# A change to a kernel

A Trainium2 kernel in raw Bass. Each change is traced through the code before it is run; then its result is given, and at the end why.

## The inputs

From the reference program:

~~~python
D_MODEL = 1024
BATCH = 1
SEQ = 1024
DEPTH = 1
CHUNK = 64
Q_BLOCK = 128
N_MIXERS = 3
SB_HEADS = 16
SB_HEAD_DIM = D_MODEL // SB_HEADS
CONV_WIDTH = 3
ML_HEADS = 8
ML_QK_DIM = D_MODEL // (2 * ML_HEADS)
ML_V_DIM = D_MODEL // ML_HEADS
ML_QK_WIDTH = ML_HEADS * ML_QK_DIM
ML_IN_WIDTH = 2 * ML_QK_WIDTH + 2 * D_MODEL + 2 * ML_HEADS
D_FF = ((8 * D_MODEL + 3 * 256 - 1) // (3 * 256)) * 256
N_SB = (DEPTH + 2) // N_MIXERS
N_GC = (DEPTH + 1) // N_MIXERS
N_ML = DEPTH // N_MIXERS
RMS_EPS = 1e-6
kernel_name = "hybrid_stickbreak_conv_mlstm_encoder"
_drawn_inputs = setup_inputs
def setup_inputs(seed: int = 0) -> dict:
    key = jax.random.key(seed)
    ks = jax.random.split(key, 20)
    f32 = jnp.float32
    def dense(k, shape):
        return jax.random.normal(k, shape, f32) * (shape[-2] ** -0.5)
    def gain(k):
        return 1.0 + 0.05 * jax.random.normal(k, (DEPTH, D_MODEL), f32)
    return {
        "x": jax.random.normal(ks[0], (BATCH, SEQ, D_MODEL), f32),
        "ln_mix_pre": gain(ks[1]),
        "ln_mix_post": gain(ks[2]),
        "ln_ffn_pre": gain(ks[3]),
        "ln_ffn_post": gain(ks[4]),
        "sb_w_qkv": dense(ks[5], (N_SB, D_MODEL, 3 * D_MODEL)),
        "sb_w_o": dense(ks[6], (N_SB, D_MODEL, D_MODEL)),
        "gc_w_in": dense(ks[7], (N_GC, D_MODEL, 3 * D_MODEL)),
        "gc_conv_w": jax.random.normal(ks[8], (N_GC, CONV_WIDTH, D_MODEL), f32) * (CONV_WIDTH ** -0.5),
        "gc_conv_b": 0.02 * jax.random.normal(ks[9], (N_GC, D_MODEL), f32),
        "gc_w_out": dense(ks[10], (N_GC, D_MODEL, D_MODEL)),
        "ml_w_in": dense(ks[11], (N_ML, D_MODEL, ML_IN_WIDTH)),
        "ml_b_i": 0.1 * jax.random.normal(ks[12], (N_ML, ML_HEADS), f32),
        "ml_b_f": 3.0 + 0.5 * jax.random.normal(ks[13], (N_ML, ML_HEADS), f32),
        "ml_w_out": dense(ks[14], (N_ML, D_MODEL, D_MODEL)),
        "ffn_w_gu": dense(ks[15], (DEPTH, D_MODEL, 2 * D_FF)),
        "ffn_w_down": dense(ks[16], (DEPTH, D_FF, D_MODEL)),
    }
def setup_inputs(seed=0):
    import zlib
    import numpy as np
    out = dict(_drawn_inputs(seed))
    spreads = {}
    factors = {}
    for name, (base, spread) in spreads.items():
        noise = np.random.default_rng([zlib.crc32(name.encode()), seed]).standard_normal(out[name].shape)
        drawn = base * np.exp(spread * noise) if base else spread * noise
        out[name] = __import__('jax').numpy.asarray(drawn.astype(out[name].dtype))
    for name, factor in factors.items():
        out[name] = (out[name] * factor).astype(out[name].dtype)
    return out
~~~

## The kernel

This version passes the check below. Parts that the changes do not touch are left out, as marked.

~~~python
from contextlib import ExitStack
import concourse.bass as bass
from concourse import mybir
F32 = mybir.dt.float32
F32R = mybir.dt.float32r
ALU = mybir.AluOpType
ACT = mybir.ActivationFunctionType
P = 128
D = 1024
SEQ = 1024
KT = D // P
NT = SEQ // P
HALF = 512
HD = 64
PAIRS = D // (2 * HD)
D_FF = ((8 * D + 3 * 256 - 1) // (3 * 256)) * 256
NF = D_FF // P
NG = NF // 2
Z_SCALE = HD ** -0.5
EPS = 1e-6
UNITS1 = 4 * PAIRS
RING = 4
UNITS = UNITS1 + 3 * NF
SLOTS = 20
GROUP = 5
ROWS = {"X": (0, 1, 6, 7), "Y": (2, 3, 4, 5)}
GROUPS = [(0, "X"), (1, "X"), (0, "Y"), (1, "Y")]
GROUP_W = 18 * P
Z_COLS = [(0, 512), (512, 1024), (1024, 1536), (1536, 1920), (1920, 2304)]
def width(r):
    return SEQ - P * r
ROW_OFF = {x: [sum(width(r) for r in rows[:k]) for k in range(4)] for x, rows in ROWS.items()}
ROW_END = {x: [ROW_OFF[x][k] + width(r) for k, r in enumerate(rows)] for x, rows in ROWS.items()}
Q_POS = {r: 4 * c + k for c, x in enumerate("XY") for k, r in enumerate(ROWS[x])}
def z_parts(x, c):
    c0, c1 = Z_COLS[c]
    parts = []
    for k, r in enumerate(ROWS[x]):
        a, e = max(c0, ROW_OFF[x][k]), min(c1, ROW_END[x][k])
        if a < e:
            parts.append((r, P * r + a - ROW_OFF[x][k], P * r + e - ROW_OFF[x][k], a, e))
    return parts
def last_chunk(x, k):
    return next(c for c, (_, c1) in enumerate(Z_COLS) if c1 >= ROW_END[x][k])
def stay_end(x, c):
    return Z_COLS[c][1] - (1 if Z_COLS[c][1] in ROW_END[x] else 0)
def rows_under(x, end):
    return sum(off < end for off in ROW_OFF[x])
T_CHUNKS = {"X": [(0, (0, 1)), (0, (2, 3)), (0, (4, 5)), (0, (6, 7)), (2, (6, 7))],
            "Y": [(0, (2, 3)), (0, (4, 5)), (0, (6, 7)), (2, (4, 5)), (2, (6, 7))]}
def t_blocks(x, c):
    k, js = T_CHUNKS[x][c]
    out, at = [], 0
    for j in js:
        ks = [m for m in (k, k + 1) if ROWS[x][m] <= j]
        out.append((j, ks, at))
        at += P * len(ks)
    return out, at
ROW_WORK = {"X": {2: [("scan", 0)], 3: [("mul", 0)], 4: [("scan", 1)], 5: [("mul", 1), ("scan", 2)],
                  6: [("scan", 3), ("mul", 2), ("mul", 3)]},
            "Y": {2: [("scan", 0)], 3: [("scan", 1), ("mul", 0)], 4: [("scan", 2), ("mul", 1)],
                  5: [("scan", 3), ("mul", 2)], 6: [("mul", 3)]}}
def row_work(s, first, tail):
    n, c = divmod(s, GROUP)
    if c < 2:
        if n == 0 and first or tail and n > 0:
            return []
        return [(n - 1, kind, k) for kind, k in ROW_WORK[GROUPS[n - 1][1]].get(c + GROUP, [])]
    return [] if tail else [(n, kind, k) for kind, k in ROW_WORK[GROUPS[n][1]].get(c, [])]
T_LAG = 7
AV_LAG = 2
T_PER_STEP = SLOTS + 2
T_START = 2 * NT
V_SLOT = {6: 0, 9: 1}
def t_slot(s):
    at = (s - T_LAG) % SLOTS
    n = s + sum(v < s for v in V_SLOT)
    if s not in V_SLOT:
        return [(n, "a", at)]
    if V_SLOT[s] == 0:
        return [(n, "a", at), (n + 1, "v", 0)]
    return [(n, "v", 1), (n + 1, "a", at)]
def t_index(p, n):
    return T_START - T_LAG + T_PER_STEP * p + n
def a_number(t_slot_of_step, s):
    return t_slot_of_step + s - T_LAG
ACC_OFF = {"v": 0, "k": 2, "q": 4}
UNIT_OFF = {"v": 0, "k": 1, "q": 2}
SPLIT_SLOT = {1: "v", 8: "k", 14: "q"}
VT_SLOT = {5: 0, 8: 1}
K_SLOT, Q_SLOT = {10: 0, 14: 1}, 17
WO_SPLIT = {s: j for j, s in enumerate((8, 9, 10, 12, 13, 15, 16, 18))}
PARTS_UPTO = [12 * (s // 5) + (0, 2, 4, 7, 9)[s % 5] for s in range(SLOTS + 1)]
def acc_base(p):
    return 4 if isinstance(p, int) and p == 0 else 10 + 6 * (p - 1)
def unit_base(p):
    return 2 if isinstance(p, int) and p == 0 else 5 + 3 * (p - 1)
def step_units(p, kind):
    return acc_base(p) + ACC_OFF[kind], unit_base(p) + UNIT_OFF[kind]
def unit_parity(par, first, kind):
    return UNIT_OFF[kind] % 2 if first else (UNIT_OFF[kind] + par) % 2
def fill_parts(s):
    parts = [("vkq"[n // 16], n % 16 // 8, n % 8) for n in range(PARTS_UPTO[s], PARTS_UPTO[s + 1])]
    return parts[:1], parts[1:]
ACC_END = acc_base(PAIRS - 1) + 2
WO_UNIT = unit_base(PAIRS - 1) + 1
T_TRANS = T_START + T_PER_STEP * PAIRS
T_END = T_TRANS + 2 * NT
O_SLOT = {19: 0, 9: 1}
TAIL_SLOTS = 10
WO_TAIL = {s: [(n // 16, n % 16 // 8, n % 8) for n in range(4 * (s - 1), 4 * s)] for s in range(1, 9)}
Z_ALL = SLOTS * PAIRS
FIRST_ACC = [("k", 0), ("q", 1), ("k", 1), ("q", 0)]
FIRST_PARTS = {3: [(0, range(0, 2))], 4: [(0, range(2, KT))], 6: [(1, range(0, 5))],
               7: [(1, range(5, KT))],
               NT: [(2, range(KT)), (3, range(KT))]}
FIRST_TILES = [4, 6, 8, 8]
def square_index(kind, t, c=0):
    return NT + 3 * t + (2 if kind == "x2" else c)
def unit_row(n):
    if n >= WO_UNIT:
        j = n - WO_UNIT
        return n if n >= UNITS1 or j == PAIRS - 1 else 6 + 4 * j
    if n < 5:
        return n
    p, kind = divmod(n - 5, 3)
    return 5 + 4 * p + (0, 2, 3)[kind]
def ring(m):
    return (0, 2, 1)[m % 3]
def encoder_layer(nc, x, g_mix_pre, g_mix_post, g_ffn_pre, g_ffn_post, units, out):
    ctx = ExitStack()
    with ctx:
        def sem(name):
            return ctx.enter_context(nc.semaphore(name))
        def alloc(stack, name, shape, dt=F32):
            return stack.enter_context(nc.sbuf_tensor(name, shape, dt))
        hnT_hi = alloc(ctx, "hnT_hi", [P, KT, SEQ], F32R)
        hnT_lo = alloc(ctx, "hnT_lo", [P, KT, SEQ], F32R)
        acc = alloc(ctx, "acc", [P, NT, D])
# ... lines 140 to 148 left out
        mhalf = alloc(ctx, "mhalf", [P, 1])
        with ExitStack() as one:
            A = alloc(one, "A", [P, 2, GROUP_W])
            with ExitStack() as qk:
                q_hi2 = alloc(qk, "q_hi2", [P, 2, SEQ], F32R)
                q_lo2 = alloc(qk, "q_lo2", [P, 2, SEQ], F32R)
                k_a = alloc(qk, "k_a", [P, 2, SEQ], F32R)
                k_b = alloc(qk, "k_b", [P, 2, SEQ], F32R)
                vT = alloc(qk, "vT", [P, HALF])
                V = alloc(qk, "V", [P, NT, 2, 3, HD], F32R)
                stay = alloc(qk, "stay", [P, GROUP_W + 4])
                AT_hi = alloc(qk, "AT_hi", [P, 2, HALF], F32R)
                AT_lo = alloc(qk, "AT_lo", [P, 2, HALF], F32R)
            with ExitStack() as tr:
                o_hi_t = alloc(tr, "o_hi_t", [P, 2, PAIRS, P], F32R)
                o_lo_t = alloc(tr, "o_lo_t", [P, 2, PAIRS, P], F32R)
                g_post_t = alloc(tr, "g_post_t", [P, D])
                x_in = alloc(tr, "x_in", [P, 2, D])
                hn_t = alloc(tr, "hn_t", [P, RING, D])
# ... lines 168 to 182 left out
        bank = [ctx.enter_context(nc.psum_tensor(f"bank{n}", [P, HALF], F32)) for n in range(8)]
        ACCB = bank[0:2]
        ZB = bank[2:4]
        TB = bank[4:6]
        OB = bank[6:8]
        FIRST_ACC_B = ACCB + OB
        GATEB, UPB = ZB, OB
        YB = ACCB + TB
        MIXB = ACCB + ZB
        FIRST_GATE_B = [ZB[0], ACCB[0], ZB[1], ACCB[1]]
        def x2(t, c=None):
            ks = slice(0, PAIRS) if c is None else slice(4 * c, 4 * c + 4)
            return acc[:, ks, t * P:(t + 1) * P]
        def blocks(ap):
            return ap.rearrange("p (k c) -> p k c", c=P)
        def token_half(ap, kind, c):
            if kind == "q":
                return ap.rearrange("p (g n) -> p g n", n=2 * P)[:, 0:4:3, :] if c == 0 else ap[:, 2 * P:6 * P]
            return ap[:, c * HALF:(c + 1) * HALF]
        OWN = [slice(0, HD), slice(HD, P)]
        OTHER = [OWN[1], OWN[0]]
        def k_tile(h, par):
            return k_b[:, par, :] if h else k_a[:, par, :]
        w_hi = [w_hi01[:, 0, :], w_hi01[:, 1, :], w_hi2[:, :], hnT_hi[:, 0, :]]
        w_lo = [w_lo01[:, 0, :], w_lo01[:, 1, :], w_lo2[:, :], hnT_lo[:, 0, :]]
        LAST_SLOT = 3
        x_tile = [sem(f"x_tile{t}") for t in range(NT)]
        raw_in = [sem("raw_in0"), sem("raw_in1")]
        gain_in = sem("gain_in")
        gain2_in = sem("gain2_in")
        gain3_in = sem("gain3_in")
# ... lines 214 to 216 left out
        zeros = sem("zeros")
# ... lines 218 to 229 left out
        t_lo = sem("t_lo")
        acc_full = sem("acc_full")
        acc_hi = sem("acc_hi")
        acc_free = sem("acc_free")
        z_full = sem("z_full")
        sig_done = sem("sig_done")
        scan_done = sem("scan_done")
        row_done = sem("row_done")
        av_done = sem("av_done")
        o_done = sem("o_done")
        o_hi = sem("o_hi")
        o_lo = sem("o_lo")
        gate_full = sem("gate_full")
        up_full = sem("up_full")
        sg_ready = sem("sg_ready")
        silu_ready = sem("silu_ready")
        prod_ready = sem("prod_ready")
        h_hi_ready = sem("h_hi_ready")
        h_ready = sem("h_ready")
# ... lines 249 to 259 left out
        def _(sp):
            for t in range(4):
                sp.dma_start(acc[:, t, :], x_tiles[:, t, :]).then_inc(x_tile[t], 16)
            sp.dma_start(raw[:, 0, :], units[0]).then_inc(raw_in[0], 16)
            for t in range(4, NT):
                sp.dma_start(acc[:, t, :], x_tiles[:, t, :]).then_inc(x_tile[t], 16)
            sp.dma_start(raw[:, 1, :], units[1]).then_inc(raw_in[1], 16)
            for n in range(2, UNITS1):
# ... lines 268 to 283 left out
        def _(act):
            def split_hi(n, slot, raw_slot, count):
                act.wait_ge(raw_in[raw_slot], count)
                nc.scalar.activation(w_hi[slot], raw[:, raw_slot, :], ACT.Copy).then_inc(w_hi_ready, 1)
            def raw_count(n, parity):
                return 16 * (n // 2 + 1) if isinstance(n, int) else 8 * (n - parity) + 16
            def t_hi_copy(index, out_ap, in_ap):
                act.wait_ge(t_full, index + 1)
                nc.scalar.activation(out_ap, in_ap, ACT.Copy).then_inc(t_hi, 1)
            act.dma_start(g_pre_s[:, :], g_mix_pre.partition_broadcast(P)).then_inc(gain_in, 16)
            def start_hi(t):
                for half in range(2):
                    n = 2 * t + half
                    t_hi_copy(n, hnT_hi[:, 4 * half:4 * half + 4, t * P:(t + 1) * P],
                              TB[n % 2][:, :].rearrange("p (k c) -> p k c", k=4))
# ... lines 299 to 311 left out
            start_hi(NT - 1)
            def qk_hi(index, kind, par, c, src):
                act.wait_ge(acc_full, index + 1)
                cols = slice(c * HALF, (c + 1) * HALF)
                for h in range(2):
                    dst = q_hi2[:, h, :] if kind == "q" else k_tile(h, par)
                    copy = nc.scalar.activation(dst[OWN[h], cols], src[OWN[h], :], ACT.Copy)
                    if kind == "q":
                        copy = nc.scalar.activation(dst[OTHER[h], cols], src[OWN[h], :], ACT.Copy)
                copy.then_inc(acc_hi, 1)
# ... lines 322 to 325 left out
            def split_next(p, par, first, kind):
                index, n = step_units(p, kind)
                slot = 1 - unit_parity(par, first, kind)
                act.wait_ge(acc_full, index)
                split_hi(n + 1, slot, slot, raw_count(n + 1, slot))
            def split_wo(j):
                n = WO_UNIT + j
                act.wait_ge(acc_full, ACC_END)
                act.wait_ge(raw_in[n % 2], 16 * (n // 2 + 1))
                nc.scalar.activation(hnT_hi[:, j, :], raw[:, n % 2, :], ACT.Copy).then_inc(w_hi_ready, 1)
            def o_copy(p, half_q):
                act.wait_ge(av_done, SLOTS * p + (SLOTS if half_q else SLOTS // 2))
                o_p = acc[:, p, :] if isinstance(p, int) else acc[:, bass.ds(p, 1), :].rearrange("q a n -> q (a n)")
                if half_q:
                    nc.scalar.activation(o_p[:, 2 * P:6 * P], OB[1][:, :], ACT.Copy).then_inc(o_done, 1)
                else:
                    nc.scalar.activation(o_p.rearrange("q (g n) -> q g n", n=2 * P)[:, 0:4:3, :],
                                         OB[0][:, :].rearrange("q (g n) -> q g n", n=2 * P),
                                         ACT.Copy).then_inc(o_done, 1)
            def o_hi_copy(t):
                act.wait_ge(o_done, 2 * PAIRS - (1 if t in ROWS["X"] else 0))
                if t >= 2:
                    act.wait_ge(mix_full, 2 * t - 2)
                nc.scalar.activation(o_hi_t[:, t % 2, :, :], acc[:, :, t * P:(t + 1) * P], ACT.Copy).then_inc(o_hi, 1)
            def step(p, par, first=False, proj=True, slots=SLOTS):
                tail = slots < SLOTS
                for s in range(slots):
                    if s in VT_SLOT and not tail:
                        c = VT_SLOT[s]
                        act.wait_ge(acc_full, acc_base(p) + c + 1)
                        act.wait_ge(acc_free, acc_base(p) + c)
                        nc.scalar.activation(vT[:, :], ACCB[c][:, :],
                                             ACT.Copy).then_inc(acc_free, 1)
                    for n, kind, at in t_slot(s):
                        g = t_index(p, n)
                        if kind == "v" and not tail:
                            if not first:
                                act.wait_ge(av_done, SLOTS * p - (4 if at == 0 else 0))
                            t_hi_copy(g, V[:, 4 * at:4 * at + 4, 0, 0:3:2, :],
                                      TB[(n - T_LAG) % 2][:, :].rearrange("p (k h c) -> p k h c", k=4, h=2))
                        elif kind == "a" and not (first and s < T_LAG) and not (tail and s >= T_LAG):
                            a = a_number(SLOTS * p, s)
                            if not (isinstance(a, int) and a < 2):
                                act.wait_ge(av_done, a - 1)
                            _, w = t_blocks(GROUPS[at // GROUP][1], at % GROUP)
                            t_hi_copy(g, AT_hi[:, (s - T_LAG) % 2, 0:w], TB[(n - T_LAG) % 2][:, 0:w])
                    if not tail:
                        n, c = divmod(s, GROUP)
                        x, before = GROUPS[n][1], GROUPS[n - 1][1]
                        z = SLOTS * p + s
                        c0, c1 = Z_COLS[c]
                        e1 = stay_end(x, c)
                        if not (first and n == 0):
                            act.wait_ge(row_done, 16 * p + 4 * (n - 1) + rows_under(before, e1 + 1))
                        act.wait_ge(z_full, z + 1)
                        nc.scalar.activation(A[:, n % 2, c0:c1], ZB[s % 2][:, 0:c1 - c0],
                                             ACT.Sigmoid, scale=Z_SCALE)
                        nc.scalar.activation(stay[:, 1 + c0:1 + e1], ZB[s % 2][:, 0:e1 - c0],
                                             ACT.Sigmoid, scale=-Z_SCALE).then_inc(sig_done, 1)
                    if s == 0 and not first and not tail:
                        qk_hi(acc_base(p) - 1, "q", par, 1, ACCB[1])
                    if proj and s in K_SLOT and not tail:
                        qk_hi(step_units(p, "k")[0] + K_SLOT[s], "k", 1 - par, K_SLOT[s], ACCB[K_SLOT[s]])
                    if proj and s == Q_SLOT and not tail:
                        qk_hi(step_units(p, "q")[0], "q", 1 - par, 0, ACCB[0])
                    if O_SLOT.get(s) == 0 and not tail:
                        o_copy(p, 0)
                    if O_SLOT.get(s) == 1 and not first:
                        o_copy(p - 1, 1)
                    if proj and s in SPLIT_SLOT:
                        split_next(p, par, first, SPLIT_SLOT[s])
                    if not proj and not tail and s in WO_SPLIT:
                        split_wo(WO_SPLIT[s])
                    if tail and s in (0, 3):
                        o_hi_copy(s // 3)
            step(0, 0, first=True)
            with act.Fori(0, PAIRS // 2 - 1) as i:
                for u in range(2):
                    step(2 * i + 1 + u, (1 + u) % 2)
            step(PAIRS - 1, 1, proj=False)
            def split_at(m, waits):
                for s, v in waits:
                    act.wait_ge(s, v)
                split_hi(UNITS1 + m, ring(m), m % 2, 16 * ((UNITS1 + m) // 2 + 1))
# ... lines 410 to 414 left out
            step(PAIRS, 0, proj=False, slots=TAIL_SLOTS)
            act.wait_ge(av_done, Z_ALL)
            act.dma_start(g_ffn_t[:, :], g_ffn_pre.partition_broadcast(P)).then_inc(gain2_in, 16)
            for t in range(NT):
# ... lines 419 to 439 left out
            def ffn_chunk(g, e, par, c):
                n = 4 * g + 2 * e + c
                act.wait_ge(up_full, n + 1)
                if not (isinstance(n, int) and n < 2):
                    act.wait_ge(h_ready, n - 1)
                gate_b = FIRST_GATE_B[2 * e + c] if isinstance(g, int) and g == 0 else GATEB[c]
                nc.scalar.activation(sg[:, c, :], gate_b[:, :], ACT.Sigmoid).then_inc(sg_ready, 1)
                act.wait_ge(prod_ready, n + 1)
                nc.scalar.activation(h_hi[:, par, e, c * HALF:(c + 1) * HALF], sg[:, c, :],
                                     ACT.Copy).then_inc(h_hi_ready, 1)
            ffn_chunk(0, 0, 0, 0)
            split_at(3, [(gate_full, 3)])
# ... lines 452 to 457 left out
                def split(off, s, count):
                    act.wait_ge(s, count)
                    n = UNITS1 + base + off
                    rp = off % 2
                    rc = 16 * (n // 2 + 1) if isinstance(n, int) else 8 * (n - rp) + 16
                    split_hi(n, ring(m_mod + off), rp, rc)
# ... lines 464 to 486 left out
        def _(pool):
# ... lines 488 to 496 left out
            def split_lo(n, slot, raw_slot):
                pool.wait_ge(w_hi_ready, n + 1)
                nc.gpsimd.tensor_tensor(w_lo[slot], raw[:, raw_slot, :], w_hi[slot].bitcast(F32),
                                        ALU.subtract).then_inc(w_ready, 1)
            def inverse_rms(col, count):
                nc.gpsimd.tensor_scalar(ms[:, col:col + 1], ss[:, col:col + 1], 1.0 / D, EPS,
                                        ALU.mult, ALU.add).then_inc(ms_done, 1)
                pool.wait_ge(ms_done, count + 1)
                nc.gpsimd.tensor_tensor(rstd[:, col:col + 1], ms[:, col:col + 1], mhalf[:, :],
                                        ALU.pow).then_inc(rstd_done, 1)
# ... lines 507 to 512 left out
            split_lo(2, 0, 0)
            def step(p, par, first=False, proj=True):
                for s in range(SLOTS):
                    if proj and s in SPLIT_SLOT:
                        kind = SPLIT_SLOT[s]
                        slot = 1 - unit_parity(par, first, kind)
                        split_lo(step_units(p, kind)[1] + 1, slot, slot)
                    if not proj and s in WO_SPLIT:
                        j = WO_SPLIT[s]
                        n = WO_UNIT + j
                        pool.wait_ge(w_hi_ready, n + 1)
                        nc.gpsimd.tensor_tensor(hnT_lo[:, j, :], raw[:, n % 2, :], hnT_hi[:, j, :].bitcast(F32),
                                                ALU.subtract).then_inc(w_ready, 1)
# ... lines 526 to 531 left out
            for t in range(NT):
                pool.wait_ge(sq_done, square_index("mix", t, 1) + 1)
                nc.gpsimd.tensor_tensor(ss[:, NT + t:NT + t + 1], ss_mix[:, 2 * t:2 * t + 1],
                                        ss_mix[:, 2 * t + 1:2 * t + 2], ALU.add).then_inc(mix_sum, 1)
                pool.wait_ge(mix_sum, t + 1)
                inverse_rms(NT + t, NT + 2 * t)
                pool.wait_ge(mix_scaled, 2 * t + 2)
                pool.wait_ge(x_again[t % 2], 16 * (t // 2 + 1))
                nc.gpsimd.tensor_tensor(x2(t), x2(t), blocks(x_in[:, t % 2, :]), ALU.add).then_inc(x2_ready, 1)
                pool.wait_ge(sq_done, square_index("x2", t) + 1)
                inverse_rms(2 * NT + t, NT + 2 * t + 1)
                if t in (1, 2):
                    split_lo(UNITS1 + t, ring(t), t % 2)
            def h_lo_chunk(g, e, par, c):
                n = 4 * g + 2 * e + c
                pool.wait_ge(h_hi_ready, n + 1)
                cols = slice(c * HALF, (c + 1) * HALF)
                nc.gpsimd.tensor_tensor(h_lo[:, par, e, cols], sg[:, c, :], h_hi[:, par, e, cols].bitcast(F32),
                                        ALU.subtract).then_inc(h_ready, 1)
# ... lines 551 to 571 left out
            for t in range(NT):
                pool.wait_ge(ysq_done, 2 * t + 2)
                nc.gpsimd.tensor_tensor(ss[:, 3 * NT + t:3 * NT + t + 1], ss[:, 2 * t:2 * t + 1],
                                        ss[:, 2 * t + 1:2 * t + 2], ALU.add).then_inc(ms_done, 1)
                pool.wait_ge(ms_done, 3 * NT + 2 * t + 1)
                nc.gpsimd.tensor_scalar(ms[:, t:t + 1], ss[:, 3 * NT + t:3 * NT + t + 1], 1.0 / D, EPS,
                                        ALU.mult, ALU.add).then_inc(ms_done, 1)
                pool.wait_ge(ms_done, 3 * NT + 2 * t + 2)
                nc.gpsimd.tensor_tensor(rstd[:, t:t + 1], ms[:, t:t + 1], mhalf[:, :],
                                        ALU.pow).then_inc(rstd_done, 1)
                if t % 2:
                    pool.wait_ge(y_scaled, t)
                    nc.gpsimd.tensor_tensor(blocks(y[:, t - 1, :]), blocks(y[:, t - 1, :]), x2(t - 1),
                                            ALU.add).then_inc(even_out, 1)
        @block.vector
        def _(dve):
            def t_lo_sub(index, out_ap, in_ap, hi_ap):
                dve.wait_ge(t_hi, index + 1)
                nc.vector.tensor_tensor(out_ap, in_ap, hi_ap.bitcast(F32), ALU.subtract).then_inc(t_lo, 1)
            def norm_lo(index, t, half):
                ks, cols = slice(4 * half, 4 * half + 4), slice(t * P, (t + 1) * P)
                t_lo_sub(index, hnT_lo[:, ks, cols], TB[index % 2][:, :].rearrange("p (k c) -> p k c", k=4),
                         hnT_hi[:, ks, cols])
            nc.vector.memset(V[:, :, :, 1, :].bitcast(F32), 0.0).then_inc(zeros, 1)
            nc.vector.memset(stay[:, :], 0.0).then_inc(zeros, 1)
            for h in range(2):
                nc.vector.memset(q_lo2[OTHER[h], h, :].bitcast(F32), 0.0).then_inc(zeros, 1)
            dve.wait_ge(consts, 5)
            dve.wait_ge(gain_in, 16)
            for t in range(NT + 1):
                if t < NT:
                    dve.wait_ge(rstd_done, t + 1)
                    if t >= 2:
                        dve.wait_ge(t_full, 2 * (t - 1))
                    nc.vector.scalar_tensor_tensor(out=hn_s[:, t % 2, :], in0=acc[:, t, :],
                                                   scalar=rstd[:, t:t + 1], in1=g_pre_s[:, :],
# ... lines 608 to 611 left out
            def qk_lo(hi_count, kind, par, c, src):
                dve.wait_ge(acc_hi, hi_count)
                cols = slice(c * HALF, (c + 1) * HALF)
                for h in range(2):
                    hi = q_hi2[OWN[h], h, cols] if kind == "q" else k_tile(h, par)[OWN[h], cols]
                    lo = q_lo2[OWN[h], h, cols] if kind == "q" else k_tile(h, par)[OTHER[h], cols]
                    sub = nc.vector.tensor_tensor(lo, src[OWN[h], :], hi.bitcast(F32), ALU.subtract)
                sub.then_inc(acc_free, 1)
            for n, (kind, c) in enumerate(FIRST_ACC):
                qk_lo(n + 1, kind, 0, c, FIRST_ACC_B[n])
            def projections(p, par, s, first, proj):
                if s == 0 and not first:
                    qk_lo(4 * p + 4, "q", par, 1, ACCB[1])
                if proj and s in K_SLOT:
                    qk_lo(4 * p + 4 + K_SLOT[s] + 1, "k", 1 - par, K_SLOT[s], ACCB[K_SLOT[s]])
                if proj and s == Q_SLOT:
                    qk_lo(4 * p + 4 + 3, "q", 1 - par, 0, ACCB[0])
            def o_lo_sub(t):
                dve.wait_ge(o_hi, t + 1)
                nc.vector.tensor_tensor(o_lo_t[:, t % 2, :, :], acc[:, :, t * P:(t + 1) * P],
                                        o_hi_t[:, t % 2, :, :].bitcast(F32), ALU.subtract).then_inc(o_lo, 1)
            def step(p, par, first=False, proj=True, slots=SLOTS):
                tail = slots < SLOTS
                for s in range(slots):
                    for n, kind, at in t_slot(s):
                        g = t_index(p, n)
                        if kind == "v" and not tail:
                            t_lo_sub(g, V[:, 4 * at:4 * at + 4, 1, 0:3:2, :],
                                     TB[(n - T_LAG) % 2][:, :].rearrange("p (k h c) -> p k h c", k=4, h=2),
                                     V[:, 4 * at:4 * at + 4, 0, 0:3:2, :])
                        elif kind == "a" and not (first and s < T_LAG) and not (tail and s >= T_LAG):
                            _, w = t_blocks(GROUPS[at // GROUP][1], at % GROUP)
                            t_lo_sub(g, AT_lo[:, (s - T_LAG) % 2, 0:w], TB[(n - T_LAG) % 2][:, 0:w], AT_hi[:, (s - T_LAG) % 2, 0:w])
                    for n, kind, k in row_work(s, first, tail):
                        h, x = GROUPS[n]
                        row = 16 * p + 4 * n + k
                        w, off = width(ROWS[x][k]), ROW_OFF[x][k]
                        st, a = stay[:, off:off + w], A[:, h, off:off + w]
                        if kind == "scan":
                            dve.wait_ge(sig_done, SLOTS * p + GROUP * n + last_chunk(x, k) + 1)
                            nc.vector.tensor_tensor_scan(st, st, diag_one[:, 0:w], 0.0, ALU.mult,
                                                         ALU.add).then_inc(scan_done, 1)
                        else:
                            dve.wait_ge(scan_done, row + 1)
                            nc.vector.tensor_tensor(a, a, st, ALU.mult).then_inc(row_done, 1)
                    if not tail:
                        projections(p, par, s, first, proj)
                    if tail and s in (0, 3):
                        o_lo_sub(s // 3)
            step(0, 0, first=True)
            with dve.Fori(0, PAIRS // 2 - 1) as i:
                for u in range(2):
                    step(2 * i + 1 + u, (1 + u) % 2)
            step(PAIRS - 1, 1, proj=False)
            step(PAIRS, 0, proj=False, slots=TAIL_SLOTS)
            def hn(t):
                dve.wait_ge(rstd_done, NT + 2 * t + 2)
                if t >= RING:
                    dve.wait_ge(t_full, T_TRANS + 2 * (t - RING) + 2)
                nc.vector.scalar_tensor_tensor(out=blocks(hn_t[:, t % RING, :]), in0=x2(t),
                                               scalar=rstd[:, 2 * NT + t:2 * NT + t + 1],
                                               in1=blocks(g_ffn_t[:, :]), op0=ALU.mult,
                                               op1=ALU.mult).then_inc(hn_ready, 1)
            dve.wait_ge(gain2_in, 32)
            for t in range(NT):
                dve.wait_ge(rstd_done, NT + 2 * t + 1)
                for c in range(2):
                    nc.vector.scalar_tensor_tensor(out=x2(t, c), in0=blocks(MIXB[(2 * t + c) % 4][:, :]),
# ... lines 680 to 686 left out
            def norm_tile(t):
                for half in range(2):
                    norm_lo(T_TRANS + 2 * t + half, t, half)
# ... lines 690 to 696 left out
            def ffn_chunk(g, e, par, c):
                n = 4 * g + 2 * e + c
                dve.wait_ge(sg_ready, n + 1)
                gate_b = FIRST_GATE_B[2 * e + c] if isinstance(g, int) and g == 0 else GATEB[c]
                nc.vector.tensor_tensor(sg[:, c, :], gate_b[:, :], sg[:, c, :], ALU.mult).then_inc(silu_ready, 1)
                dve.wait_ge(silu_ready, n + 1)
                nc.vector.tensor_tensor(sg[:, c, :], UPB[c][:, :], sg[:, c, :], ALU.mult).then_inc(prod_ready, 1)
            for e in range(2):
                for c in range(2):
                    ffn_chunk(0, e, 0, c)
            dve.wait_ge(y_zero, 1)
            def y_add(g, k):
                n = 16 * g + k
                dve.wait_ge(y_full, n + 1)
                cols = slice((k % 2) * HALF, (k % 2 + 1) * HALF)
                nc.vector.tensor_tensor(y[:, k // 2, cols], YB[k % 4][:, :], y[:, k // 2, cols],
                                        ALU.add).then_inc(y_free, 1)
            with dve.Fori(0, (NG - 1) // 2) as i:
                for u in range(2):
# ... lines 716 to 718 left out
                    for c in range(2):
                        ffn_chunk(g, 1, par, c)
                    dve.wait_ge(prod_ready, 4 * g + 4)
                    for k in range(16):
                        y_add(g - 1, k)
            dve.wait_ge(y_free, 16 * (NG - 1))
            dve.wait_ge(gain3_in, 16)
            def scale_out(t, cols):
                dve.wait_ge(rstd_done, 3 * NT + t + 1)
                nc.vector.scalar_tensor_tensor(out=y[:, t, cols], in0=y[:, t, cols], scalar=rstd[:, t:t + 1],
                                               in1=g_out[:, cols], op0=ALU.mult, op1=ALU.mult).then_inc(y_scaled, 1)
            def add_out(t, cols, count):
                dve.wait_ge(y_scaled, count)
                nc.vector.tensor_tensor(blocks(y[:, t, cols]), blocks(y[:, t, cols]),
                                        acc[:, cols.start // P:cols.stop // P, t * P:(t + 1) * P],
                                        ALU.add).then_inc(odd_out, 1)
            for t in range(NT):
                y_add(NG - 1, 2 * t)
# ... lines 737 to 746 left out
        def _(pe):
            def project_tiles(kind, c, slot, kts, dst):
                out_ap = dst[:, :].rearrange("p (g n) -> p g n", n=2 * P) if kind == "q" and c == 0 else dst[:, :]
                for kt in kts:
                    wh = w_hi[slot][:, kt * P:(kt + 1) * P]
                    wl = w_lo[slot][:, kt * P:(kt + 1) * P]
                    hi, lo = (token_half(t[:, kt, :], kind, c) for t in (hnT_hi, hnT_lo))
                    nc.tensor.matmul(out_ap, wh, hi, start=(kt == 0), stop=False)
                    nc.tensor.matmul(out_ap, wh, lo, start=False, stop=False)
                    mm = nc.tensor.matmul(out_ap, wl, hi, start=False, stop=(kt == KT - 1))
                if kts[-1] == KT - 1:
                    mm.then_inc(acc_full, 1)
            def transpose_norm(n, src, half):
                if n >= 2:
                    pe.wait_ge(t_lo, n - 1)
                for q in range(4):
                    k = 4 * half + q
                    mm = nc.tensor.transpose(TB[n % 2][:, q * P:(q + 1) * P], src[:, k * P:(k + 1) * P], ident[:, :])
                mm.then_inc(t_full, 1)
            pe.wait_ge(consts, 5)
            pe.wait_ge(zeros, 4)
            for t in range(NT + 1):
                if t < NT:
                    pe.wait_ge(hn_ready, t + 1)
                    for half in range(2):
                        transpose_norm(2 * t + half, hn_s[:, t % 2, :], half)
                for n, kts in FIRST_PARTS.get(t, []):
                    kind, c = FIRST_ACC[n]
                    unit = "kq".index(kind)
                    pe.wait_ge(w_ready, unit + 1)
                    pe.wait_ge(t_lo, 2 * FIRST_TILES[n])
                    project_tiles(kind, c, unit, kts, FIRST_ACC_B[n])
            def fill(p, par, first, parts, proj):
                for kind, c, kt in parts:
                    if proj or kind == "v":
                        index, n = step_units(p, kind)
                        if c == 0 and kt == 0:
                            pe.wait_ge(w_ready, n + 1)
                        if kt == 0:
                            pe.wait_ge(acc_free, index + c - 1)
                        project_tiles(kind, c, unit_parity(par, first, kind), range(kt, kt + 1), ACCB[c])
            def wo_part(t, c, j):
# ... lines 789 to 798 left out
                if j == PAIRS - 1:
                    mm.then_inc(mix_full, 1)
            def step(p, par, first=False, proj=True, slots=SLOTS):
                tail = slots < SLOTS
                for s in range(slots):
                    dp, at = (0, s - AV_LAG) if s >= AV_LAG else (-1, s - AV_LAG + SLOTS)
                    if not (first and s < T_LAG + AV_LAG) and not (tail and s >= T_LAG + AV_LAG):
                        z = (at - T_LAG) % SLOTS
                        h, x = GROUPS[z // GROUP]
                        half_q = "XY".index(x)
                        g = next(n for n, kind, _ in t_slot(at) if kind == "a")
                        if z % (SLOTS // 2) == 0 and not (first or isinstance(p, int) and p == 0):
                            pe.wait_ge(o_done, 2 * (p - 1) + half_q + 1)
                        pe.wait_ge(t_lo, t_index(p + dp, g) + 1)
                        blocks_, _ = t_blocks(x, z % GROUP)
                        for m, (j, ks, c0) in enumerate(blocks_):
                            w = P * len(ks)
                            dst = OB[half_q][:, P * ks[0]:P * ks[0] + w]
                            vh = V[:, j, 0, h:h + 2, :].rearrange("p a c -> p (a c)")
                            vl = V[:, j, 1, h:h + 2, :].rearrange("p a c -> p (a c)")
                            hi, lo = AT_hi[:, (s - T_LAG) % 2, c0:c0 + w], AT_lo[:, (s - T_LAG) % 2, c0:c0 + w]
                            nc.tensor.matmul(dst, vl, hi, start=(z % (SLOTS // 2) == 0 and m == 0), stop=False,
                                             skip_group_check=True)
                            nc.tensor.matmul(dst, vh, hi, start=False, stop=False, skip_group_check=True)
                            mm = nc.tensor.matmul(dst, vh, lo, start=False,
                                                  stop=(z % (SLOTS // 2) == SLOTS // 2 - 1 and m == 1),
                                                  skip_group_check=True)
                        mm.then_inc(av_done, 1)
                    if not tail:
                        fill(p, par, first, fill_parts(s)[0], proj)
                    for n, kind, at in t_slot(s):
                        g = t_index(p, n)
                        if kind == "v" and not tail:
                            pe.wait_ge(t_lo, g - 1)
                            pe.wait_ge(acc_free, acc_base(p) + 1 + at)
                            for q in range(4):
                                mm = nc.tensor.transpose(TB[(n - T_LAG) % 2][:, q * P:(q + 1) * P],
                                                         vT[:, q * P:(q + 1) * P], ident[:, :])
                            mm.then_inc(t_full, 1)
                        elif kind == "a" and not (first and s < T_LAG) and not (tail and s >= T_LAG):
                            pe.wait_ge(t_lo, g - 1)
                            group, c = divmod(at, GROUP)
                            h, x = GROUPS[group]
                            group -= 4 if s < T_LAG else 0
                            pe.wait_ge(row_done, 16 * p + 4 * group + T_CHUNKS[x][c][0] + 2)
                            for j, ks, c0 in t_blocks(x, c)[0]:
                                for q, k in enumerate(ks):
                                    src = ROW_OFF[x][k] + P * (j - ROWS[x][k])
                                    mm = nc.tensor.transpose(TB[(n - T_LAG) % 2][:, c0 + q * P:c0 + (q + 1) * P],
                                                             A[:, h, src:src + P], ident[:, :])
                            mm.then_inc(t_full, 1)
                    if not tail:
                        n, c = divmod(s, GROUP)
# ... lines 852 to 861 left out
                        for m, (r, a, e, c0, c1) in enumerate(parts):
# ... lines 863 to 865 left out
                            mm = nc.tensor.matmul(dst, q_lo2[:, h, qs], kk[:, a:e], start=False, stop=True)
                        mm.then_inc(z_full, 1)
                        fill(p, par, first, fill_parts(s)[1], proj)
                    elif s in WO_TAIL:
# ... lines 870 to 885 left out
            def gate_up(is_up, c, slot, bank_ap):
                cols = slice(c * HALF, (c + 1) * HALF)
                for kt in range(KT):
                    wh = w_hi[slot][:, kt * P:(kt + 1) * P]
                    wl = w_lo[slot][:, kt * P:(kt + 1) * P]
                    nc.tensor.matmul(bank_ap, wh, hnT_hi[:, kt, cols], start=(kt == 0), stop=False)
                    nc.tensor.matmul(bank_ap, wh, hnT_lo[:, kt, cols], start=False, stop=False)
                    mm = nc.tensor.matmul(bank_ap, wl, hnT_hi[:, kt, cols], start=False, stop=(kt == KT - 1))
                mm.then_inc(up_full if is_up else gate_full, 1)
            def gate_up_first(m, c):
                pe.wait_ge(w_ready, UNITS1 + m + 1)
                if m % 2 == 0:
                    dst = FIRST_GATE_B[m + c]
                else:
                    dst = UPB[c]
                    if m == 3:
                        pe.wait_ge(prod_ready, c + 1)
                gate_up(m % 2 == 1, c, ring(m), dst[:, :])
            def norm_transpose(t):
                pe.wait_ge(hn_ready, NT + t + 1)
                for half in range(2):
                    transpose_norm(T_TRANS + 2 * t + half, hn_t[:, t % RING, :], half)
# ... lines 908 to 911 left out
            for t, m in ((RING, 0), (RING + 2, 2)):
                gate_up_first(m, 0)
                norm_transpose(t)
                norm_transpose(t + 1)
            def down(g, par, slots, last=False):
                pe.wait_ge(h_ready, 4 * g + 4)
                for k in range(16):
# ... lines 919 to 948 left out
def kernel(**inputs):
# ... lines 950 to 954 left out
    def col_units(w, n):
        return w[:, n * P:(n + 1) * P].reshape(KT, P, P).transpose(1, 0, 2).reshape(P, D)
# ... lines 957 to 980 left out
    args = [nc.dram_tensor(n, t.shape, _mybir.dt.from_np(t.dtype), kind="ExternalInput").ap()
            for n, t in arrays.items()]
    args.append(nc.dram_tensor("out_0", a["x"].shape, _mybir.dt.float32, kind="ExternalOutput").ap())
# ... lines 984 to 987 left out
~~~

## The check

Each version is built for the chip and then run in the instruction-level simulator with its race detector on. The run must end, and the outputs must be finite and agree with the reference within bounds. A version can fail by a data race, a semaphore race, a deadlock, NaN or inf, wrong values, a read of memory that it has not written, or a refusal by the build. The simulator fills memory that was never written with NaN and refuses most reads of bytes that still belong to an earlier tile.

## Change 1, to the kernel above

~~~diff
--- before.py
+++ after.py
@@ -106,8 +106,10 @@
 WO_UNIT = unit_base(PAIRS - 1) + 1
 T_TRANS = T_START + T_PER_STEP * PAIRS
 T_END = T_TRANS + 2 * NT
-O_SLOT = {19: 0, 9: 1}
-TAIL_SLOTS = 10
+O_COPY = {14: (0, 0), 19: (0, 1), 4: (-1, 2), 9: (-1, 3)}
+O_ADD = {15: (0, 0), 0: (-1, 1), 5: (-1, 2), 10: (-1, 3)}
+TAIL_SLOTS = 11
+TAIL_O = {0: 0, 3: 1}
 WO_TAIL = {s: [(n // 16, n % 16 // 8, n % 8) for n in range(4 * (s - 1), 4 * s)] for s in range(1, 9)}
 Z_ALL = SLOTS * PAIRS
 FIRST_ACC = [("k", 0), ("q", 1), ("k", 1), ("q", 0)]
@@ -155,7 +157,7 @@
                 k_a = alloc(qk, "k_a", [P, 2, SEQ], F32R)
                 k_b = alloc(qk, "k_b", [P, 2, SEQ], F32R)
                 vT = alloc(qk, "vT", [P, HALF])
-                V = alloc(qk, "V", [P, NT, 2, 3, HD], F32R)
+                V = alloc(qk, "V", [P, NT, 4, HD], F32R)
                 stay = alloc(qk, "stay", [P, GROUP_W + 4])
                 AT_hi = alloc(qk, "AT_hi", [P, 2, HALF], F32R)
                 AT_lo = alloc(qk, "AT_lo", [P, 2, HALF], F32R)
@@ -201,6 +203,14 @@
             return ap[:, c * HALF:(c + 1) * HALF]
         OWN = [slice(0, HD), slice(HD, P)]
         OTHER = [OWN[1], OWN[0]]
+        def values(o_p, group):
+            h, x = GROUPS[group]
+            return (o_p.rearrange("q (g n) -> q g n", n=2 * P)[OWN[h], 0:4:3, :] if x == "X"
+                    else o_p[OWN[h], 2 * P:6 * P])
+        def values_bank(group, part):
+            h, x = GROUPS[group]
+            b = OB[h][part, :]
+            return b.rearrange("q (g n) -> q g n", n=2 * P) if x == "X" else b
         def k_tile(h, par):
             return k_b[:, par, :] if h else k_a[:, par, :]
         w_hi = [w_hi01[:, 0, :], w_hi01[:, 1, :], w_hi2[:, :], hnT_hi[:, 0, :]]
@@ -236,6 +246,7 @@
         scan_done = sem("scan_done")
         row_done = sem("row_done")
         av_done = sem("av_done")
+        o_moved = sem("o_moved")
         o_done = sem("o_done")
         o_hi = sem("o_hi")
         o_lo = sem("o_lo")
@@ -333,17 +344,13 @@
                 act.wait_ge(acc_full, ACC_END)
                 act.wait_ge(raw_in[n % 2], 16 * (n // 2 + 1))
                 nc.scalar.activation(hnT_hi[:, j, :], raw[:, n % 2, :], ACT.Copy).then_inc(w_hi_ready, 1)
-            def o_copy(p, half_q):
-                act.wait_ge(av_done, SLOTS * p + (SLOTS if half_q else SLOTS // 2))
+            def o_move(p, group):
+                act.wait_ge(av_done, SLOTS * p + GROUP * (group + 1))
                 o_p = acc[:, p, :] if isinstance(p, int) else acc[:, bass.ds(p, 1), :].rearrange("q a n -> q (a n)")
-                if half_q:
-                    nc.scalar.activation(o_p[:, 2 * P:6 * P], OB[1][:, :], ACT.Copy).then_inc(o_done, 1)
-                else:
-                    nc.scalar.activation(o_p.rearrange("q (g n) -> q g n", n=2 * P)[:, 0:4:3, :],
-                                         OB[0][:, :].rearrange("q (g n) -> q g n", n=2 * P),
-                                         ACT.Copy).then_inc(o_done, 1)
+                nc.scalar.activation(values(o_p, group), values_bank(group, OTHER[GROUPS[group][0]]),
+                                     ACT.Copy).then_inc(o_moved, 1)
             def o_hi_copy(t):
-                act.wait_ge(o_done, 2 * PAIRS - (1 if t in ROWS["X"] else 0))
+                act.wait_ge(o_done, 4 * PAIRS - (2 if t in ROWS["X"] else 0))
                 if t >= 2:
                     act.wait_ge(mix_full, 2 * t - 2)
                 nc.scalar.activation(o_hi_t[:, t % 2, :, :], acc[:, :, t * P:(t + 1) * P], ACT.Copy).then_inc(o_hi, 1)
@@ -361,7 +368,7 @@
                         if kind == "v" and not tail:
                             if not first:
                                 act.wait_ge(av_done, SLOTS * p - (4 if at == 0 else 0))
-                            t_hi_copy(g, V[:, 4 * at:4 * at + 4, 0, 0:3:2, :],
+                            t_hi_copy(g, V[:, 4 * at:4 * at + 4, 0:4:3, :],
                                       TB[(n - T_LAG) % 2][:, :].rearrange("p (k h c) -> p k h c", k=4, h=2))
                         elif kind == "a" and not (first and s < T_LAG) and not (tail and s >= T_LAG):
                             a = a_number(SLOTS * p, s)
@@ -388,16 +395,15 @@
                         qk_hi(step_units(p, "k")[0] + K_SLOT[s], "k", 1 - par, K_SLOT[s], ACCB[K_SLOT[s]])
                     if proj and s == Q_SLOT and not tail:
                         qk_hi(step_units(p, "q")[0], "q", 1 - par, 0, ACCB[0])
-                    if O_SLOT.get(s) == 0 and not tail:
-                        o_copy(p, 0)
-                    if O_SLOT.get(s) == 1 and not first:
-                        o_copy(p - 1, 1)
+                    if s in O_COPY and not (first and O_COPY[s][0] < 0):
+                        dp, group = O_COPY[s]
+                        o_move(p + dp, group)
                     if proj and s in SPLIT_SLOT:
                         split_next(p, par, first, SPLIT_SLOT[s])
                     if not proj and not tail and s in WO_SPLIT:
                         split_wo(WO_SPLIT[s])
-                    if tail and s in (0, 3):
-                        o_hi_copy(s // 3)
+                    if tail and s in TAIL_O:
+                        o_hi_copy(TAIL_O[s])
             step(0, 0, first=True)
             with act.Fori(0, PAIRS // 2 - 1) as i:
                 for u in range(2):
@@ -592,7 +598,6 @@
                 ks, cols = slice(4 * half, 4 * half + 4), slice(t * P, (t + 1) * P)
                 t_lo_sub(index, hnT_lo[:, ks, cols], TB[index % 2][:, :].rearrange("p (k c) -> p k c", k=4),
                          hnT_hi[:, ks, cols])
-            nc.vector.memset(V[:, :, :, 1, :].bitcast(F32), 0.0).then_inc(zeros, 1)
             nc.vector.memset(stay[:, :], 0.0).then_inc(zeros, 1)
             for h in range(2):
                 nc.vector.memset(q_lo2[OTHER[h], h, :].bitcast(F32), 0.0).then_inc(zeros, 1)
@@ -626,6 +631,11 @@
                     qk_lo(4 * p + 4 + K_SLOT[s] + 1, "k", 1 - par, K_SLOT[s], ACCB[K_SLOT[s]])
                 if proj and s == Q_SLOT:
                     qk_lo(4 * p + 4 + 3, "q", 1 - par, 0, ACCB[0])
+            def o_add(p, group):
+                dve.wait_ge(o_moved, 4 * p + group + 1)
+                o_p = acc[:, p, :] if isinstance(p, int) else acc[:, bass.ds(p, 1), :].rearrange("q a n -> q (a n)")
+                o = values(o_p, group)
+                nc.vector.tensor_tensor(o, values_bank(group, OWN[GROUPS[group][0]]), o, ALU.add).then_inc(o_done, 1)
             def o_lo_sub(t):
                 dve.wait_ge(o_hi, t + 1)
                 nc.vector.tensor_tensor(o_lo_t[:, t % 2, :, :], acc[:, :, t * P:(t + 1) * P],
@@ -636,9 +646,9 @@
                     for n, kind, at in t_slot(s):
                         g = t_index(p, n)
                         if kind == "v" and not tail:
-                            t_lo_sub(g, V[:, 4 * at:4 * at + 4, 1, 0:3:2, :],
+                            t_lo_sub(g, V[:, 4 * at:4 * at + 4, 1:3, :],
                                      TB[(n - T_LAG) % 2][:, :].rearrange("p (k h c) -> p k h c", k=4, h=2),
-                                     V[:, 4 * at:4 * at + 4, 0, 0:3:2, :])
+                                     V[:, 4 * at:4 * at + 4, 0:4:3, :])
                         elif kind == "a" and not (first and s < T_LAG) and not (tail and s >= T_LAG):
                             _, w = t_blocks(GROUPS[at // GROUP][1], at % GROUP)
                             t_lo_sub(g, AT_lo[:, (s - T_LAG) % 2, 0:w], TB[(n - T_LAG) % 2][:, 0:w], AT_hi[:, (s - T_LAG) % 2, 0:w])
@@ -656,8 +666,11 @@
                             nc.vector.tensor_tensor(a, a, st, ALU.mult).then_inc(row_done, 1)
                     if not tail:
                         projections(p, par, s, first, proj)
-                    if tail and s in (0, 3):
-                        o_lo_sub(s // 3)
+                    if s in O_ADD and not (first and O_ADD[s][0] < 0):
+                        dp, group = O_ADD[s]
+                        o_add(p + dp, group)
+                    if tail and s in TAIL_O:
+                        o_lo_sub(TAIL_O[s])
             step(0, 0, first=True)
             with dve.Fori(0, PAIRS // 2 - 1) as i:
                 for u in range(2):
@@ -764,7 +777,7 @@
                     mm = nc.tensor.transpose(TB[n % 2][:, q * P:(q + 1) * P], src[:, k * P:(k + 1) * P], ident[:, :])
                 mm.then_inc(t_full, 1)
             pe.wait_ge(consts, 5)
-            pe.wait_ge(zeros, 4)
+            pe.wait_ge(zeros, 3)
             for t in range(NT + 1):
                 if t < NT:
                     pe.wait_ge(hn_ready, t + 1)
@@ -805,23 +818,20 @@
                     if not (first and s < T_LAG + AV_LAG) and not (tail and s >= T_LAG + AV_LAG):
                         z = (at - T_LAG) % SLOTS
                         h, x = GROUPS[z // GROUP]
-                        half_q = "XY".index(x)
                         g = next(n for n, kind, _ in t_slot(at) if kind == "a")
-                        if z % (SLOTS // 2) == 0 and not (first or isinstance(p, int) and p == 0):
-                            pe.wait_ge(o_done, 2 * (p - 1) + half_q + 1)
+                        group = 4 * (p - (s < T_LAG + AV_LAG)) + z // GROUP
+                        if z % GROUP == 0 and not (isinstance(group, int) and group < 2):
+                            pe.wait_ge(o_done, group - 1)
                         pe.wait_ge(t_lo, t_index(p + dp, g) + 1)
                         blocks_, _ = t_blocks(x, z % GROUP)
                         for m, (j, ks, c0) in enumerate(blocks_):
                             w = P * len(ks)
-                            dst = OB[half_q][:, P * ks[0]:P * ks[0] + w]
-                            vh = V[:, j, 0, h:h + 2, :].rearrange("p a c -> p (a c)")
-                            vl = V[:, j, 1, h:h + 2, :].rearrange("p a c -> p (a c)")
+                            dst = OB[h][:, P * ks[0]:P * ks[0] + w]
+                            v = V[:, j, 2 * h:2 * h + 2, :].rearrange("p a c -> p (a c)")
                             hi, lo = AT_hi[:, (s - T_LAG) % 2, c0:c0 + w], AT_lo[:, (s - T_LAG) % 2, c0:c0 + w]
-                            nc.tensor.matmul(dst, vl, hi, start=(z % (SLOTS // 2) == 0 and m == 0), stop=False,
+                            nc.tensor.matmul(dst, v, hi, start=(z % GROUP == 0 and m == 0), stop=False,
                                              skip_group_check=True)
-                            nc.tensor.matmul(dst, vh, hi, start=False, stop=False, skip_group_check=True)
-                            mm = nc.tensor.matmul(dst, vh, lo, start=False,
-                                                  stop=(z % (SLOTS // 2) == SLOTS // 2 - 1 and m == 1),
+                            mm = nc.tensor.matmul(dst, v, lo, start=False, stop=(z % GROUP == GROUP - 1 and m == 1),
                                                   skip_group_check=True)
                         mm.then_inc(av_done, 1)
                     if not tail:
~~~

### Trace

**Step 1. The hunks, in order.**
- Constants: `O_SLOT` becomes `O_COPY` and `O_ADD`; `TAIL_SLOTS` goes from 10 to 11; `TAIL_O` is new.
- `V` shrinks from `[P, NT, 2, 3, HD]` to `[P, NT, 4, HD]`.
- New helpers `values` and `values_bank`; new semaphore `o_moved`.
- ACT: `o_copy` becomes `o_move`, one per group. `o_hi_copy` waits on new `o_done` counts. The V hi copy goes to `0:4:3`.
- DVE: the V memset is removed, `o_add` is new, and V lo goes to `1:3`.
- PE: `zeros` is awaited at 3. AV writes `OB[h]`, with two matmuls per block, `start` per group and a new `o_done` wait.

**Step 2. Does the V layout give each matmul the right halves?**
Hi writes `0:4:3`, so head 0 goes to index 0 and head 1 to 3. Lo writes `1:3`, so head 0 goes to 1 and head 1 to 2. All shapes are [P,4,2,64], matching the TB view `(k h c)`. `2 * h:2 * h + 2` gives [hi0, lo0] for h=0 and [lo1, hi1] for h=1. Output partitions 0-63 hold hi0 or lo1, and 64-127 hold lo0 or hi1. `OWN[h]` is therefore the hi product and `OTHER[h]` the lo product for both heads. The streams `hi` and `lo` of AT both pass through, so the sum holds all three old terms plus lo·lo, which is a gain in accuracy. All four indices are written, so no zero block is needed and no unwritten byte is read.

**Step 3. Bank contents and accumulate bits.**
`OB[0]` serves group 0 (X), then 2 (Y); `OB[1]` serves 1 and 3. `start` falls at z = 0, 5, 10, 15 with m == 0. For X chunk 0, block j=0 writes columns 0-127 and clears the whole bank's bits, by the Trainium skill's PSUM page. Block j=1 writes 0-255: it adds on the first 128 and overwrites the rest. Chunk 4, `(2, (6, 7))`, adds into columns that chunk 3's siblings started. `T_CHUNKS` has exactly five chunks per group, so each group is a complete sum. Only one accumulation is open per bank.

**Step 4. Columns of the destination.**
X rows (0,1,6,7) sit at bank columns 128k. `values` takes blocks 0 and 3 of 256, which are tokens 0-255 and 768-1023. Y takes 256:768. Bank and destination are both [64,2,256] or [64,512]. ACT reads 64 partitions at 64 or 0 and writes at 0 or 64, the same kind of shifted copy as `dst[OTHER[h], cols]` from `src[OWN[h], :]`. DVE has one PSUM input and one SBUF input at the same partitions, with fp32 output to SBUF. Both are legal.

**Step 5. Can PE overwrite a bank still being read?**
Group number G = 4·pair + z//5. AV z runs at s = z+9, so z=0 is at s=9, z=10 at s=19, and z=11..19 at s=0..8 of the next step. `4 * (p - (s < T_LAG + AV_LAG))` takes off one pair exactly at s<9.
- p=0: s=9 is G=0 and s=14 is G=1, no wait. s=19 is G=2 and waits `o_done` ≥ 1.
- p=1: s=4 is z=15, G=3, waits 2. s=9 is G=4, waits 3. s=14 is G=5, waits 4.
- Tail p=8: s=4 is G=31, waits 30.

The previous user of the bank is G-2, whose add is the (G-1)th increment. DVE adds at s=15, 0, 5, 10 in group order, so the count is one-to-one. `o_add` itself waits `o_moved` ≥ 4p+group+1, so the ACT read has ended too. ACT and DVE never read one bank together, and PE meanwhile writes the other bank.

**Step 6. Is each move after its last AV?**
`o_move` waits 20p + 5(group+1). Group 0 needs z=4, at s=13, and is moved at 14. Group 1 needs s=18, moved at 19. Group 2 needs s=3, moved at 4. Group 3 needs s=8, moved at 9. The counts match `av_done`.

**Step 7. Can the new waits form a cycle?**
PE s=19 needs DVE s=15, which needs ACT 14, which needs PE 13. ACT 14 also needs z_full 14 and group 1 rows, whose last multiplies are at DVE 11. PE s=4 needs DVE 0, needing ACT 19 of the last step; its sigmoids need group 2's multiplies, the last at DVE 16. PE s=9 needs DVE 5, then ACT 4, then PE 3. PE s=14 needs DVE 10, then ACT 9, then PE 8; ACT 9 needs group 0's rows, from DVE 6. Every chain goes backwards in slots.

DVE slot 0 runs `qk_lo` before `o_add`. It needs ACT slot 0, which does not need that add outside the tail.

**Step 8. The tail.**
ACT slot 0 calls `o_hi_copy(0)`, waiting `o_done` ≥ 30. Increment 30 is pair 7 group 1, at DVE tail slot 0. Does DVE block first on `o_lo_sub(0)`? In the code, `o_add` precedes it, and its `o_moved` ≥ 30 came from ACT s=19 of p=7. DVE's `t_lo_sub` at slot 0 needs ACT's `t_hi_copy`, which is earlier in ACT's slot. It goes through.

The value 30 covers all X adds, so tiles 0 and 1 are complete. Y tiles wait 32, the add at DVE slot 10, which `TAIL_SLOTS = 11` reaches; ten would have missed it. At s=10, `row_work` returns [] since n=2 in the tail, AV is skipped at s≥9, the `a` part at s≥7, and `WO_TAIL` ends at 8. ACT does moves at 4 and 9 and nothing at 10. Total moves and adds are both 32.

**Step 9. The removed memset.**
Remaining increments of `zeros` are stay (1) and q_lo2 (2), so 3, matching `wait_ge(zeros, 3)`. No other wait on `zeros` is printed.

**Step 10. V reuse.**
ACT rewrites j 0-3 after `av_done` ≥ 20p-4, when z=15 (j 2,3) is done. The rest, z=16..19, uses j 4-7. The second half waits 20p. DVE's lo follows through `t_hi`. AV at s=11 (z=2, j 4,5) waits a `t_lo` index beyond the second v. This is sound.

**Step 11. Overlay shift.**
`V` falls from 12288 to 8192 bytes, so stay and AT move down 4096. `hn_t` (16384 bytes) starts in the middle of `k_b`: 4096 + vT 2048 + V 8192 leaves 2048 bytes over stay. Is stay finished? Its last reader is the DVE multiply, whose `row_done` leads to PE's transposes, AV, o, mix and then `rstd_done`, which `hn` awaits. `g_ffn_t` is loaded after `av_done` ≥ `Z_ALL`. The other overlay tensors and some loads are in lines left out and cannot be checked.

**Step 12. Accumulator rows and later OB users.**
`acc[:, p, :]` held x, consumed in the prologue long before AV. `o_add`'s in-place operand comes from ACT behind `o_moved`. `UPB` reuses OB; ACT's wait for 32 adds before Y tiles leads through mix to `hn_ready`, so PE follows. In the loops, `p - True` and a DVE dynamic slice are new expression forms. ACT already used the same `bass.ds` form, and nothing printed forbids either.

**Step 13. Weighing.**
No fault was found. The riskiest new access is PE's restart of `OB[h]` every ten AV slots while ACT and DVE drain it, closed by `pe.wait_ge(o_done, group - 1)`. Residual risk lies in the unseen overlay lines and the builder's handling of the dynamic DVE operand. The forecast is a pass.

Verdict before the run: it passes the check (chance of passing: 87 in 100).

### Result

The version passed the check. It also gave the right result on a Trainium2 chip.

## Why change 1 passed

A near version deadlocked:

~~~text
DeadlockException: Deadlock detected!
simulate(): machine quiescent with 22 timeline(s) still parked — deadlock:
  core 0 I-1384: parked on SemWait { wait: SyncWait { sync_type: semaphore, id: 140, ant_name: Some("o_done"), wait_mode: sem_ge_imm, wait_value: Some(32), wait_reg: None }, receive_overhead_ns: 4 }
  core 0 I-1875: parked on SemWait { wait: SyncWait { sync_type: semaphore, id: 120, ant_name: Some("sq_done"), wait_mode: sem_ge_imm, wait_value: Some(11), wait_reg: None }, receive_overhead_ns: 35 }
[cut]
~~~

From that version to this one:

~~~diff
--- before.py
+++ after.py
@@ -109,5 +109,5 @@
 O_COPY = {14: (0, 0), 19: (0, 1), 4: (-1, 2), 9: (-1, 3)}
 O_ADD = {15: (0, 0), 0: (-1, 1), 5: (-1, 2), 10: (-1, 3)}
-TAIL_SLOTS = 10
+TAIL_SLOTS = 11
 TAIL_O = {0: 0, 3: 1}
 WO_TAIL = {s: [(n // 16, n % 16 // 8, n % 8) for n in range(4 * (s - 1), 4 * s)] for s in range(1, 9)}
~~~

The easiest place to break was the drain of the last group. `O_ADD` gives group 3 of a pair to slot 10 of the next step, through the entry `10: (-1, 3)`. For the last pair the next step is the tail, and its loop is `for s in range(slots)`. `TAIL_SLOTS = 11` makes slot 10 its last slot.

Each of the 8 pairs increments `o_done` 4 times, 32 in all. `o_hi_copy` waits for `4 * PAIRS - (2 if t in ROWS["X"] else 0)`: 30 for X tiles and 32 for Y tiles, of which tile 2 is the first.

With `TAIL_SLOTS = 10` the tail still runs the adds at slots 0 and 5, but not the one at 10, so `o_done` stops at 31. The message shows I-1384 parked on `o_done` at 32, likely the Scalar engine in `o_hi_copy(2)`. I-1875 waits for `sq_done` at 11, which equals `square_index("x2", 0) + 1`. That is likely Pool at tile 0, behind squares that the stuck queue never issues; the squaring lines are left out.

The rule comes from the code: a wait cannot pass when fewer increments are issued than it asks for. The message confirms it.

The trace in hindsight. Step 8 decided it: it found the add at slot 10, the total of 32, and that ten slots "would have missed it". The near run confirms that.

Step 3 is false in "adds into columns that chunk 3's siblings started". For X, chunks 0 to 3 all have k = 0 and write only columns 0-255. Chunk 4, `(2, (6, 7))`, is the first to write 256-511: j=6 overwrites 256-383 where the bits are clear, then j=7 adds there and overwrites 384-511. The sum is still complete.

Steps 11 and 12 left the unseen overlay lines and the Vector engine's dynamic slice open; the pass settles both for the checker, and the correct chip result agrees for that run.

To carry over. When work on a finished group is deferred to slots of the next step, check that the shortened tail step reaches the highest slot holding such work, and count the increments issued in all against the largest value awaited.
